# A change to a kernel

A Trainium2 kernel in raw Bass. Each change is traced through the code before it is run; then its result is given, and at the end why.

## The inputs

From the reference program:

~~~python
D_MODEL = 1024
BATCH = 1
SEQ = 256
DEPTH = 2
CTX_LEN = 256
GRID_W = 64
HEAD_DIM = 64
ROPE_THETA = 10000.0
EPS = 1e-6
NEG_INF = -1e30
D_FF = 2816
N_BRANCH = 4
BRANCH_W = 256
WA_Q_HEADS = 4
WA_KV_HEADS = 2
WA_WINDOW = 128
WA_BLOCK = 128
NA_HEADS = 4
NA_ROWS = 8
NA_COLS = 16
NA_QCOLS = 16
NA_KCOLS = 32
GA_Q_HEADS = 4
GA_KV_HEADS = 2
GA_BLOCK = 128
SSM_HEADS = 4
SSM_HEAD_DIM = 64
SSM_GROUPS = 2
SSM_STATE = 128
SSM_CONV = 5
SSM_CHUNK = 128
SSM_INNER = SSM_HEADS * SSM_HEAD_DIM
SSM_CONV_CH = SSM_INNER + 2 * SSM_GROUPS * SSM_STATE
IN_SIZES = (WA_Q_HEADS * HEAD_DIM, WA_KV_HEADS * HEAD_DIM, WA_KV_HEADS * HEAD_DIM,
            NA_HEADS * HEAD_DIM, NA_HEADS * HEAD_DIM, NA_HEADS * HEAD_DIM,
            GA_Q_HEADS * HEAD_DIM, GA_KV_HEADS * HEAD_DIM, GA_KV_HEADS * HEAD_DIM,
            SSM_INNER, SSM_CONV_CH, 2 * SSM_HEADS,
            N_BRANCH * D_MODEL)
kernel_name = 'hybrid_flow_backbone'
~~~

The reference program's inputs, by name, type and shape:

~~~text
x: float32 [1, 256, 1024]
c: float32 [1, 1024]
ctx: float32 [1, 256, 1024]
c_ctx: float32 [1024]
w_mod: float32 [2, 1024, 9216]
b_mod: float32 [2, 9216]
norm_ffn1: float32 [2, 1024]
ffn1_w_gate: float32 [2, 1024, 2816]
ffn1_w_up: float32 [2, 1024, 2816]
ffn1_w_down: float32 [2, 2816, 1024]
norm_mix: float32 [2, 1024]
w_in: float32 [2, 1024, 6920]
b_gate: float32 [2, 4096]
attn_sink: float32 [2, 4]
na_rpb: float32 [2, 4, 15, 31]
qk_norm_q: float32 [2, 64]
qk_norm_k: float32 [2, 64]
ssm_conv_w: float32 [2, 5, 768]
ssm_conv_b: float32 [2, 768]
ssm_dt_bias: float32 [2, 2, 4]
ssm_a_log: float32 [2, 2, 4]
ssm_d: float32 [2, 4]
ssm_norm: float32 [2, 256]
w_branch: float32 [2, 4, 256, 1024]
w_out: float32 [2, 1024, 1024]
norm_ffn2: float32 [2, 1024]
ffn2_w_gate: float32 [2, 1024, 2816]
ffn2_w_up: float32 [2, 1024, 2816]
ffn2_w_down: float32 [2, 2816, 1024]
final_norm: float32 [1024]
~~~

## The kernel

This version passes the check below. Parts that the changes do not touch are left out, as marked.

~~~python
from contextlib import ExitStack
import numpy as np
import concourse.bass as bass
from concourse import mybir
F32 = mybir.dt.float32
F32R = mybir.dt.float32r
ALU = mybir.AluOpType
ACT = mybir.ActivationFunctionType
AX_X = mybir.AxisListType.X
P = 128
LAYERS = 2
D = 1024
DC = D // P
LAT, CTX = 256, 256
TOK = LAT + CTX
FF = 2816
HD = 64
EPS = 1e-6
NEG = -1e30
BIG = 8.0
SCALE = HD ** -0.5
GRID_W, NA_ROWS, NA_COLS = 64, 8, 16
ROWS = LAT // GRID_W
CONV = 5
DT_COL = 2816
GATE_COL = DT_COL + 8
MOD_CHUNKS = 9 * DC
AQ, AK, AV, BQ, BK, BV, CQ, CK, CV, Z, XS, SB_, SC_ = 0, 2, 3, 4, 6, 8, 10, 12, 13, 14, 16, 18, 20
IN_CHUNKS = 22
QCHUNKS = [AQ, AQ + 1, BQ, BQ + 1, CQ, CQ + 1, Z, Z + 1]
KCHUNKS = [c for c in range(IN_CHUNKS) if c not in QCHUNKS]
VCHUNKS = [AV, BV, BV + 1, CV]
NORMED = [CQ, CQ + 1, CK]
ROTATED = [CQ, CQ + 1, CK, AQ, AQ + 1, AK]
SWAPPED = [AK, CK]
IN_ORDER = [XS, XS + 1, SB_, SB_ + 1, SC_, SC_ + 1, CQ, CQ + 1, CK, AQ, AQ + 1, AK, AV, BV, BV + 1, CV,
            Z, Z + 1, BQ, BQ + 1, BK, BK + 1]
PREP = {0: [("conv", 0)], 1: [("conv", 1)], 2: [("conv", 2)], 3: [("conv", 3)], 4: [("conv", 4)], 5: [("conv", 5)],
# ... lines 39 to 42 left out
V_BMOD, V_NORM, V_BGATE = 0, 72, 96
V_CONVW, V_CONVB, V_SNORM, V_QG, V_KG, V_FIN = 0, 30, 36, 38, 39, 40
PACK2 = 48
CONST_COLS = {}
# ... lines 47 to 52 left out
CONSTS = _at
FIRST_CONSTS = CONST_COLS["ones"][1]
def constants():
    c = np.zeros((P, CONSTS), np.float32)
    def put(name, a):
        lo, hi = CONST_COLS[name]
        c[:a.shape[0], lo:hi] = a
# ... lines 60 to 78 left out
    put("wmask", np.concatenate([np.where(np.abs(t * P + p - k) <= 128, 0.0, NEG) for t in range(2)], 1).astype(np.float32))
    qc, kc = p % GRID_W, k % GRID_W
    start = np.clip(qc - NA_COLS // 2, 0, GRID_W - NA_COLS)
    ok = (kc >= start) & (kc < start + NA_COLS)
    put("nvalid", np.where(ok, BIG, 0.0).astype(np.float32))
    put("nneg", np.where(ok, 0.0, NEG).astype(np.float32))
    pos = np.arange(LAT)
    axes = np.stack([pos // GRID_W, pos % GRID_W], 0).astype(np.float32)
    inv = (np.float32(1.0) / (np.float32(10000.0) ** (np.arange(HD // 4, dtype=np.float32) * np.float32(4.0) / np.float32(HD)))).astype(np.float32)
    ang = np.zeros((P, LAT), np.float32)
# ... lines 89 to 97 left out
class Signal:
    def __init__(self, nc, ctx, name, values, by=1):
        self.sem = ctx.enter_context(nc.semaphore(name))
        self.name, self.values, self.by, self.count = name, values, by, 0
    def done(self, ins, step=None):
        ins.then_inc(self.sem, self.by)
        self.count += self.by
        self.values[self.name, step] = self.count
    def mark(self, step):
        self.values[self.name, step] = self.count
    def wait(self, eng, step):
        eng.wait_ge(self.sem, self.values.get((self.name, step), self.by))
class Unit:
    def __init__(self, kind, rows, dmas):
        self.kind, self.rows, self.dmas = kind, rows, dmas
SLOTS = 4
SLOT_ROWS = 10
PARTS = [(0, 8), (8, 8), (16, 6)]
MOD_FIRST = 16
MOD_AT = {(0, 1, 0): (0, 16, 1), (0, 1, 1): (0, 32, 1), (0, 1, 2): (0, 48, 2),
          (0, 2, 0): (1, 0, 1), (0, 2, 1): (1, 16, 1), (0, 2, 2): (1, 32, 1),
          (1, 1, 0): (1, 44, 1), (1, 1, 2): (1, 60, 1)}
PORTIONS = {(0, "in"): (0, 2 * DC, (0,), ()), (0, "gate"): (2 * DC, 3 * DC, (), (0,)), (0, "rest"): (3 * DC, 9 * DC, (1, 2), (1, 2)),
# ... lines 121 to 123 left out
    def stage(name, n, kind, rows, dmas=1):
        first[name] = len(units)
        units.extend(Unit(kind, rows, dmas) for _ in range(n))
# ... lines 127 to 149 left out
def build(nc, values, x, c, ctx_tokens, c_ctx, w_mod, b_mod, norm_ffn1, ffn1_w_gate, ffn1_w_up, ffn1_w_down,
          norm_mix, w_in, b_gate, attn_sink, na_rpb, qk_norm_q, qk_norm_k, ssm_conv_w, ssm_conv_b, ssm_dt_bias,
          ssm_a_log, ssm_d, ssm_norm, w_branch, w_out, norm_ffn2, ffn2_w_gate, ffn2_w_up, ffn2_w_down, final_norm,
          consts, out):
# ... lines 154 to 156 left out
    with ExitStack() as ctx:
        def sb(name, shape, dt=F32, where=ctx):
            return where.enter_context(nc.sbuf_tensor(name, shape, dt))
        def signal(name, by=1):
            return Signal(nc, ctx, name, values, by)
        X = sb("X", [P, DC, TOK])
# ... lines 163 to 203 left out
        with ExitStack() as region:
            Q = sb("Q", [P, 8, TOK], F32, region)
            with ExitStack() as mixer:
                K = sb("K", [P, 14, TOK], F32, mixer)
# ... lines 208 to 219 left out
        bias_rows = nc.dram_tensor("bias_rows", (LAYERS, 4, 2 * ROWS - 1, GRID_W, P), F32, kind="Internal").ap()
        mod_rows = nc.dram_tensor("mod_rows", (LAYERS, 2, 4, MOD_CHUNKS * P), F32, kind="Internal").ap()
        bank = [ctx.enter_context(nc.psum_tensor(f"bank{b}", [P, TOK], F32)) for b in range(8)]
        def const(name):
            lo, hi = CONST_COLS[name]
            return cst[:, lo:hi]
        def chunk(c):
            return Q[:, QCHUNKS.index(c)] if c in QCHUNKS else K[:, KCHUNKS.index(c)]
        loaded = [ctx.enter_context(nc.semaphore(f"loaded{s}")) for s in range(SLOTS)]
        unit_done = ctx.enter_context(nc.semaphore("unit_done"))
        hi_made = ctx.enter_context(nc.semaphore("hi_made"))
        lo_made = ctx.enter_context(nc.semaphore("lo_made"))
        silu_done = ctx.enter_context(nc.semaphore("silu_done"))
        inner_made = ctx.enter_context(nc.semaphore("inner_made"))
        inner_hi_made = ctx.enter_context(nc.semaphore("inner_hi_made"))
        inner_lo_made = ctx.enter_context(nc.semaphore("inner_lo_made"))
        added = ctx.enter_context(nc.semaphore("added"))
        gate_done = ctx.enter_context(nc.semaphore("gate_done"))
        gated = ctx.enter_context(nc.semaphore("gated"))
        branch_added = ctx.enter_context(nc.semaphore("branch_added"))
        mod_copied = ctx.enter_context(nc.semaphore("mod_copied"))
        mod_stored = ctx.enter_context(nc.semaphore("mod_stored"))
        mod_loads = signal("mod_loads", 16)
        mod_turned = signal("mod_turned")
        start_loads = signal("start_loads", 16)
        const_loads = signal("const_loads", 16)
        cond_loads = signal("cond_loads", 16)
        pack_loads = signal("pack_loads", 16)
        layer_loads = signal("layer_loads", 16)
        bias_loads = signal("bias_loads", 16)
        rows_written = signal("rows_written", 16)
        out_stored = signal("out_stored", 16)
        pe_start = signal("pe_start")
# ... lines 253 to 304 left out
        def attention_tasks(last_layer):
            return [(br, h, st, qt) for br in range(3) for h in range(4) for st in range(1 if last_layer else 2) for qt in range(2)]
        SOURCES = (2, 3, 0, 1)
        def first_part(last_layer, t):
            per = 1 if last_layer else 2
            return t // per if t % per == 0 else None
        def second_part(last_layer, t):
            per = 1 if last_layer else 2
            return t // per if t % per == per - 1 else None
        def spread_head(slot):
            return slot // 5 if slot is not None and slot % 5 == 0 and slot < 20 else None
        def source_step(slot):
            if slot is None or slot < 0 or slot >= 20 or slot % 5 == 0:
                return None
            h, i = slot // 5, slot % 5 - 1
            return 4 * h + i, h, SOURCES[i]
        def behind(slot, lag):
            return None if slot is None else slot - lag
        def value_column(br, h):
            return (h // 2 * HD, P + h * HD, 3 * P + h // 2 * HD)[br]
        def dve_link(dve, ins):
            dve_chain.done(ins, dve_chain.count)
            dve.wait_ge(dve_chain.sem, dve_chain.count)
        def act_link(act, ins):
            act_chain.done(ins, act_chain.count)
            act.wait_ge(act_chain.sem, act_chain.count)
        block = ctx.enter_context(nc.Block())
        def tokens(l, name):
            return LAT if l == LAYERS - 1 and name in ("q", "merge", "ffn2") else TOK
        def in_tokens(l, c):
            return tokens(l, "q") if c in QCHUNKS or c >= SC_ else TOK
        def streams(n):
            return range(n // LAT)
# ... lines 338 to 350 left out
        COND_AT = 256 + 2 * PACK2
        def start_chunks(i):
            return range(2 * i, 2 * i + 2)
        TURN_AT = 5
        def next_norm(l, name):
            if name == (1, 2):
                return (l, "mix"), TOK
            if name == "out":
                return (l, 2), tokens(l, "ffn2")
            if name == (2, 2):
                return ((l + 1, 1), TOK) if l + 1 < LAYERS else (("final", 0), LAT)
            return None, 0
        n_roots = {next_norm(l, name)[0]: 3 * l + i for l in range(LAYERS) for i, name in enumerate([(1, 2), "out", (2, 2)])}
        def next_modulation(l, name, d):
            if (l, name, d) == (0, (1, 0), 0):
                return [(0, "gate")]
            if name == (1, 2) and d == TURN_AT:
                return [(l, "rest")]
            return [(l + 1, "in")] if name == (2, 2) and d == TURN_AT and l + 1 < LAYERS else []
        @block.sync
        def _(sp):
            def columns(w, l, col, rows=None, row0=0):
                v = w[l].rearrange("(c p) n -> p c n", p=P)
                if rows is not None:
                    v = v[:, row0:row0 + rows, :]
                return v[:, :, bass.ds(col, P)]
            def load(u, i, per, *sources):
                unit = units[u]
                if u >= SLOTS or not isinstance(i, int):
                    old = units[u - SLOTS + per[0]]
                    if old.kind == "mod":
                        sp.wait_ge(unit_done, u - SLOTS + 1 + i * per[0])
                    else:
                        sp.wait_ge(lo_made, old.product - per[1] + 1 + i * per[1])
                for rows, src in sources:
                    sp.dma_start(raw[unit.slot][:, rows[0]:rows[1], :], src).then_inc(loaded[unit.slot], 16)
            def stage(u0, n, source):
                for j in range(SLOTS):
                    load(u0 + j, 0, (0, 0), *source(j))
                turns = (n - SLOTS) // SLOTS
                if turns > 0:
                    with sp.Fori(1, turns + 1) as i:
                        for j in range(SLOTS):
                            load(u0 + j, i, (SLOTS, SLOTS), *source(i * SLOTS + j))
                for j in range(SLOTS * (turns + 1), n):
                    load(u0 + j, 0, (0, 0), *source(j))
            cond_loads.done(sp.dma_start(cond_in[0:DC, :], c.rearrange("a (r c) -> (a r) c", c=P)))
            cond_loads.done(sp.dma_start(cond_in[DC:2 * DC, :], c_ctx.rearrange("(r c) -> r c", c=P)), "all")
            for l in range(LAYERS):
                if l == 0:
                    stage(first["mod"], MOD_FIRST, lambda j: [((0, DC), columns(w_mod, 0, j * P))])
                for ffn in (1, 2):
                    wg, wu, wd = ffn_weights[ffn]
                    if ffn == 2:
# ... lines 405 to 407 left out
                        def merge_unit(k, d, i):
                            load(u0 + k, i, (SLOTS, SLOTS) if not isinstance(i, int) else (0, 0),
                                 ((0, DC), columns(w_in, l, GATE_COL + k * D + d * P)),
                                 ((DC, DC + 2), w_branch[l, k].rearrange("(c p) n -> p c n", p=P)[:, :, bass.ds(d * P, P)]))
                        for k in range(4):
                            merge_unit(k, 0, 0)
# ... lines 414 to 422 left out
                        def turn_loads(i, per):
                            for j in range(4):
                                for q in range(ahead):
                                    load(u0 + step * j + q, i, per, ((0, DC), columns(
                                        w_mod, extra[0], i * (4 * ahead * P) + (extra[1] + ahead * j + q) * P)))
                                load(u0 + step * j + step - 1, i, per,
                                     ((0, DC), columns((wg, wu)[j % 2], l, i * (2 * P) + (c0 + j // 2) * P)))
# ... lines 430 to 437 left out
        def split_hi(act, n, i=0, per=(0, 0)):
            if n >= len(product_units):
                return
            unit = units[product_units[n]]
            act.wait_ge(loaded[unit.slot], unit.loaded + i * (16 * unit.dmas * per[0] // SLOTS))
            if n >= 2:
                act.wait_ge(unit_done, product_units[n - 2] + 1 + i * per[0])
            act.activation(w_hi[n % 2][:, 0:unit.rows, :], raw[unit.slot][:, 0:unit.rows, :], ACT.Copy).then_inc(hi_made, 1)
        def split_lo(dve, n, i=0, per=(0, 0)):
            if n >= len(product_units):
                return
            unit = units[product_units[n]]
            dve.wait_ge(hi_made, n + 1 + i * per[1])
            dve.tensor_tensor(w_lo[n % 2][:, 0:unit.rows, :], raw[unit.slot][:, 0:unit.rows, :],
                              w_hi[n % 2][:, 0:unit.rows, :].bitcast(F32), ALU.subtract).then_inc(lo_made, 1)
        def turns(eng, n_turns, body):
            body(0)
            if n_turns > 2:
                with eng.Fori(1, n_turns - 1) as i:
                    body(i)
            if n_turns > 1:
                body(n_turns - 1)
        def at(u0, j, i, step=1):
            j = step * j + step - 1
            return (u0 + 4 * step * i + j, 0, (0, 0)) if isinstance(i, int) else (u0 + j, i, (4 * step, 4))
        def step_of(l, ffn, part):
            return 1 + MOD_AT[l, ffn, part][2] if (l, ffn, part) in MOD_AT else 1
# ... lines 465 to 470 left out
        portion_fours = {(0, "in"): MOD_FIRST // 4, (0, "gate"): mod_first[0, 1, 1], (0, "rest"): mod_first[0, 2, 0],
                         (1, "in"): mod_first[1, 1, 0], (1, "rest"): mod_first["end"]}
        @block.tensor
        def _(pe):
            def product(u, i, per, psum, rows, rhs, before=None, row0=0, signal_it=True):
# ... lines 476 to 487 left out
            def first_pair(a, b, n, key, between=None):
                for u, i, per in (a, b):
                    pe.wait_ge(lo_made, units[u].product + 1 + i * per[1])
                for step in range(DC + 2):
                    for which, ((u, _, _), k) in enumerate(((a, step), (b, step - 2))):
                        if not 0 <= k < DC:
                            continue
                        if which == 0:
                            h_made.wait(pe, (*key, k))
                        s = units[u].product % 2
                        psum, hi, lo = bank[which][:, 0:n], h_hi[:, k, 0:n], h_lo[:, k, 0:n]
                        pe.matmul(psum, w_hi[s][:, k, :], hi, start=(k == 0), stop=False)
                        pe.matmul(psum, w_hi[s][:, k, :], lo, start=False, stop=False)
                        mm = pe.matmul(psum, w_lo[s][:, k, :], hi, start=False, stop=(k == DC - 1))
                        if k == DC - 1:
                            mm.then_inc(unit_done, 1)
                            if which == 0 and between:
                                between()
            def h_rhs(n):
                return lambda k: (h_hi[:, k, 0:n], h_lo[:, k, 0:n])
            def sum_square(key, n, k):
                squares.wait(pe, (key, k))
                mm = pe.matmul(bank[6][:, 0:n], const("ones"), wa[:, k % 2, 0:n], start=(k == 0), stop=(k == DC - 1))
                sums.done(mm, (key, k))
            def modulation(u, i, per, j, m):
                unit = units[u]
                pe.wait_ge(loaded[unit.slot], unit.loaded + i * (16 * per[0] // SLOTS))
                if j == 0 and m is not None:
                    pe.wait_ge(mod_copied, m)
                for k in range(DC):
                    rows = slice(32 * (k % 4), 32 * (k % 4) + 32)
                    mm = pe.matmul(bank[7][rows, j * P:(j + 1) * P], cact[:, k, :], raw[unit.slot][:, k, :],
                                   start=(k < 4), stop=(k >= 4))
                mm.then_inc(unit_done, 1)
            def turn_modulation(l, portion):
                mod_loads.wait(pe, (l, portion))
                r0, r1, _, _ = PORTIONS[l, portion]
                n = r1 - r0
                pe.wait_ge(mod_copied, portion_fours[l, portion])
                for s in range(2):
                    for j in range(4):
                        mm = pe.matmul(bank[7][:, s * MOD_CHUNKS + r0:s * MOD_CHUNKS + r1], scores_flat[0:n, (4 * s + j) * P:(4 * s + j + 1) * P],
                                       const("ident")[0:n, 0:n], start=(j == 0), stop=(j == 3))
                mod_turned.done(mm, (l, portion))
# ... lines 532 to 559 left out
            def between(l, name, d):
                key, n = next_norm(l, name)
                if key and d > 0:
                    sum_square(key, n, d - 1)
                for args in next_modulation(l, name, d):
                    turn_modulation(*args)
                if key and d == DC - 1:
                    sum_square(key, n, d)
            def down(l, ffn, part, n):
                u0, a0 = first["down", l, ffn, part], add_first[l, (ffn, part)]
                rows = PARTS[part][1]
                last = inner_first[l, ffn, part] + rows
                for d in range(DC):
                    if a0 + d >= 2:
                        pe.wait_ge(added, a0 + d - 1)
                    product(u0 + d, 0, (0, 0), bank[4 + d % 2][:, 0:n], rows, lambda k: (inner_hi[:, k, 0:n], inner_lo[:, k, 0:n]),
                            (lambda k: pe.wait_ge(inner_lo_made, last - rows + k + 1)) if d == 0 else None)
                    between(l, (ffn, part), d)
            def prepare(l, step, i):
# ... lines 579 to 625 left out
                elif step == "cum":
                    prepared.wait(pe, (l, "tok", 0))
                    act_prepared.wait(pe, (l, "swap", 0))
                    for st in range(2):
                        n_mm = 0
                        for j in range(2):
                            for src, tri in ((tokf, "trif"), (tokb, "trib")):
                                strip = const(tri)[:, P - j * P:P - j * P + LAT]
                                mm = pe.matmul(bank[5][0:8, st * LAT:(st + 1) * LAT], src[:, 2 * st + j, :], strip,
                                               start=(n_mm == 0), stop=(n_mm == 3))
                                n_mm += 1
                elif step == "tot":
                    prepared.wait(pe, (l, "x", 0))
                    for j in range(2):
                        mm = pe.matmul(bank[6][:, 0:8], const("ones"), tok[:, 2 + j, 8:16], start=(j == 0), stop=(j == 1))
                elif step == "cumtok":
                    prepared.wait(pe, (l, "cum", 0))
                    for t in range(4):
                        mm = pe.transpose(bank[4][:, t * 8:t * 8 + 8], dt_t[:, t * P:(t + 1) * P], const("ident")[0:8, 0:8])
                else:
                    return
                prep_done.done(mm, (l, step, i))
            cond_loads.wait(pe, "all")
            const_loads.wait(pe, "first")
            pe_start.done(pe.transpose(bank[0][:, COND_AT:COND_AT + 2 * DC], cond_in[:, :], const("ident")[0:2 * DC, 0:2 * DC]), "cond")
            def turn_packs():
                start_loads.wait(pe, "all")
                for l in range(LAYERS):
                    pe.transpose(bank[0][:, l * P:(l + 1) * P], pack1[:, l, :], const("ident"))
                for l in range(LAYERS):
                    mm = pe.transpose(bank[0][:, 256 + l * PACK2:256 + (l + 1) * PACK2], pack2[:, l, :], const("ident")[0:PACK2, 0:PACK2])
                pe_start.done(mm, "packs")
            for l in range(LAYERS):
                last_layer = l == LAYERS - 1
                if l == 0:
                    cond_ready.wait(pe, "c")
                    cleared.wait(pe, "all")
                    for i in range(MOD_FIRST // 4):
                        for j in range(4):
                            modulation(*at(first["mod"], j, i), j, i or None)
                        if i == 1:
                            turn_packs()
                        for k in start_chunks(i):
                            if k == 0:
                                pack_loads.wait(pe, "all")
                            if k >= 3:
                                start_copied.wait(pe, ("x", k - 3))
                            for t in range(4):
                                mm = pe.transpose(bank[1 + k % 3][:, t * P:(t + 1) * P], x_in[:, t, k * P:(k + 1) * P], const("ident"))
                            pe_start.done(mm, ("x", k))
                            if k > 0:
                                sum_square((0, 1), TOK, k - 1)
                    sum_square((0, 1), TOK, DC - 1)
                    turn_modulation(0, "in")
                for part in range(len(PARTS)):
                    up(l, 1, part, TOK)
                    down(l, 1, part, TOK)
                u0 = first["in", l]
                for pos, c in enumerate(IN_ORDER):
                    if pos >= 4:
                        projected.wait(pe, (l, IN_ORDER[pos - 4]))
                    if pos == 0:
                        pe.wait_ge(inner_made, inner_first[l, 1, 2] + PARTS[2][1])
                        first_pair((u0, 0, (0, 0)), (u0 + 1, 0, (0, 0)), TOK, (l, "mix"))
                    if pos >= 2:
                        product(u0 + pos, 0, (0, 0), bank[pos % 4][:, 0:in_tokens(l, c)], DC, h_rhs(in_tokens(l, c)))
                    for step, i in PREP.get(pos, ()):
                        prepare(l, step, i)
                tasks = attention_tasks(last_layer)
                n_tasks = len(tasks)
                n = tokens(l, "q")
                def mix(job):
                    br, h, st, _ = tasks[2 * job]
                    if job >= 1:
                        y_stored.wait(pe, (l, job - 1))
                    turned_copied.wait(pe, (l, 2 * job + 1))
                    row = HD * (h % 2)
                    v0 = value_column(br, h)
                    tiles = range(4) if st == 0 else range(2, 4)
                    for t in tiles:
                        mm = pe.matmul(bank[4][row:row + HD, 0:LAT], v_tok[:, t, v0:v0 + HD], turned_probs[job % 2][:, t, :],
                                       start=(t == tiles[0]), stop=(t == tiles[-1]))
                    mixed.done(mm, (l, job))
                def spread_sums(h, r):
                    if h > 0 or r > 0:
                        spread.wait(pe, (l, h - 1 + r, 1 - r))
                    mm = pe.matmul(bank[6][:, :], const("sel")[0:8, (4 * r + h) * P:(4 * r + h + 1) * P], dt_t[:, :],
                                   start=True, stop=True)
                    cum_spread.done(mm, (l, h, r))
                for t in range(n_tasks + 5):
                    head = spread_head(first_part(last_layer, t))
                    if t == 0:
                        projected.wait(pe, (l, IN_ORDER[-1]))
                        act_prepared.wait(pe, (l, "swap", 0))
                        prepared.wait(pe, (l, "cumtok", 0))
                    if head is not None:
                        spread_sums(head, 0)
                    if t < n_tasks:
                        br, h, st, qt = tasks[t]
                        if t >= 2:
                            exped.wait(pe, (l, t - 2))
                        row = HD * (h % 2)
                        q = chunk((AQ, BQ, CQ)[br] + h // 2)[row:row + HD, st * LAT + qt * P:st * LAT + (qt + 1) * P]
                        if br == 1:
                            k = chunk(BK + h // 2)
                        elif h // 2 == h % 2:
                            k = chunk((AK, None, CK)[br])
                        else:
                            k = k_swap[:, br // 2]
                        keys = slice(0, TOK) if st == 0 else slice(LAT, TOK)
                        mm = pe.matmul(bank[t % 2][:, 0:TOK - keys.start], q, k[row:row + HD, keys], start=True, stop=True)
                        scored.done(mm, (l, t))
                    if 2 <= t < n_tasks + 2:
                        s = t - 2
                        if s >= 2:
                            turned_copied.wait(pe, (l, s - 2))
                        normalised.wait(pe, (l, s))
                        for kt in range(4 if tasks[s][2] == 0 else 2):
                            mm = pe.transpose(bank[2 + s % 2][:, kt * P:(kt + 1) * P], probs[:, s % 2, kt * P:(kt + 1) * P], const("ident"))
                        turned.done(mm, (l, s))
                    if t % 2 == 0 and 0 <= (t - 4) // 2 < n_tasks // 2:
                        mix((t - 4) // 2)
                    slot = second_part(last_layer, t)
                    head = spread_head(slot)
                    if head is not None:
# ... lines 751 to 761 left out
                    if found:
# ... lines 763 to 766 left out
                        weighed.wait(pe, (l, step))
                        row = HD * (h % 2)
                        mm = pe.matmul(bank[7][row:row + HD, 0:nn], x_tok[:, s, h * HD:(h + 1) * HD], weighed_by[step % 2][:, 0:nn],
                                       start=(step % 4 == 0), stop=(step % 4 == 3))
                        ssm_done.done(mm, (l, step))
# ... lines 772 to 814 left out
        def _(act):
            def square(key, n, k):
                if k >= 2:
                    sums.wait(act, (key, k - 2))
                squares.done(act.activation(wa[:, k % 2, 0:n], X[:, k, 0:n], ACT.Square), (key, k))
            def root(key, psum_signal, step, psum, dst, scale):
                psum_signal.wait(act, step)
                roots.done(act.activation(dst, psum, ACT.Sqrt, bias=eps_col[0:psum.shape[0], 0:1], scale=scale), key)
            def norm_block(l, which, n, mod_i):
                root((l, which), sums, ((l, which), DC - 1), bank[6][:, 0:n], rstd[:, 0:n], 1.0 / D)
                vectors.wait(act, (l, "in" if mod_i == 0 else "rest"))
                for k in range(DC):
                    normed.wait(act, (l, which, k))
                    for st in streams(n):
                        cols = slice(st * LAT, (st + 1) * LAT)
                        ins = act.activation(h_hi[:, k, cols], wa[:, k % 2, cols], ACT.Identity,
                                             bias=mod[:, 3 * mod_i * DC + k, st:st + 1])
                    h_hi_made.done(ins, (l, which, k))
            def up(l, ffn, part, n):
# ... lines 834 to 836 left out
                def body(i):
                    straight = isinstance(i, int)
                    for j in range(4):
# ... lines 840 to 850 left out
                        if j % 2 == 1:
                            act.wait_ge(inner_made, i * 2 + (c + 1))
                            act.activation(inner_hi[:, bass.ds(i * 2 + j // 2, 1), 0:n], wb[:, (j // 2) % 2:(j // 2) % 2 + 1, 0:n],
                                           ACT.Copy).then_inc(inner_hi_made, 1)
                turns(act, PARTS[part][1] // 2, body)
            def copy_modulation(done, m):
                act.wait_ge(unit_done, done)
                if not (isinstance(m, int) and m == 0):
                    act.wait_ge(mod_stored, m * 32)
                act.activation(mod_row[:, :], bank[7][:, :], ACT.Copy).then_inc(mod_copied, 1)
            def block_splits(l, name, u0):
                key, n = next_norm(l, name)
                for d in range(DC):
                    if key and d == 0:
                        act.activation(early_root[:, n_roots[key]:n_roots[key] + 1], eps_col[:, 0:1], ACT.Sqrt)
                    split_hi(act, units[u0].product + d + 2)
                    if key:
                        act.wait_ge(added, add_first[l, name] + d + 1)
                        square(key, n, d)
            def prepare(l, step, i):
# ... lines 871 to 892 left out
                elif step == "dt":
# ... lines 894 to 899 left out
                    soft.done(act.activation(da_t[:, :], dt_t[:, :], ACT.Ln, bias=const("ones")[0:8, 0:1]), (l, "dt"))
            const_loads.done(act.dma_start(cst[:, 0:FIRST_CONSTS], consts[:, 0:FIRST_CONSTS]), "first")
            pack_loads.done(act.dma_start(x_in[:, 0:2, :], x[0].rearrange("(t p) d -> p t d", p=P)))
            pack_loads.done(act.dma_start(x_in[:, 2:4, :], ctx_tokens[0].rearrange("(t p) d -> p t d", p=P)), "all")
            start_loads.done(act.dma_start(pack1[0:MOD_CHUNKS, :, :], b_mod.rearrange("l (r c) -> r l c", c=P)))
            for n, w in enumerate((norm_ffn1, norm_mix, norm_ffn2)):
# ... lines 906 to 917 left out
            for l in range(LAYERS):
                start_loads.done(act.dma_start(pack2[V_FIN:V_FIN + DC, l, :], final_norm.rearrange("(r c) -> r c", c=P)))
            start_loads.mark("all")
            cleared.wait(act, "all")
            pe_start.wait(act, "cond")
            for st in range(2):
                cond_ready.done(act.activation(cact[:, :, st], bank[0][:, COND_AT + st * DC:COND_AT + (st + 1) * DC], ACT.Silu), "c")
            for l in range(LAYERS):
                last_layer = l == LAYERS - 1
                if l == 0:
                    for i in range(MOD_FIRST // 4):
# ... lines 929 to 934 left out
                        for k in start_chunks(i):
# ... lines 936 to 938 left out
                            square((0, 1), TOK, k)
                    const_loads.done(act.dma_start(cst[:, FIRST_CONSTS:CONSTS], consts[:, FIRST_CONSTS:CONSTS]), "all")
                    for s in range(2):
                        split_hi(act, s)
# ... lines 943 to 950 left out
                for pos, c in enumerate(IN_ORDER):
                    n = in_tokens(l, c)
                    split_hi(act, units[u0 + pos].product + 2)
                    act.wait_ge(unit_done, u0 + pos + 1)
                    src = bank[pos % 4][:, 0:n]
                    if XS <= c < XS + 6:
                        i = c - XS
                        if i >= 2:
                            convolved.wait(act, (l, i - 2))
                        else:
                            pads_cleared.wait(act, l)
                        ins = act.activation(padded[i % 2][:, 0:n // LAT, 2:2 + LAT], src.rearrange("p (s t) -> p s t", t=LAT), ACT.Copy)
                    else:
                        ins = act.activation(chunk(c)[:, 0:n], src, ACT.Silu if c in (Z, Z + 1) else ACT.Copy)
                    projected.done(ins, (l, c))
                    for step, i in PREP.get(pos, ()):
# ... lines 967 to 970 left out
                def store_y(job):
                    br, h, st, _ = tasks[2 * job]
                    row = HD * (h % 2)
                    mixed.wait(act, (l, job))
                    y_stored.done(act.activation(chunk((AQ, BQ, CQ)[br] + h // 2)[row:row + HD, st * LAT:(st + 1) * LAT],
                                                 bank[4][row:row + HD, 0:LAT], ACT.Copy), (l, job))
                def copy_spread(h, r):
                    cum_spread.wait(act, (l, h, r))
                    if h > 0:
                        decay_arg.wait(act, (l, 4 * h - 1, r))
                    spread.done(act.activation(wa[:, r, :], bank[6][:, :], ACT.Copy), (l, h, r))
# ... lines 982 to 1045 left out
                def merge_turn(d):
                    straight = isinstance(d, int)
                    for k in range(4):
                        _, ii, per = at(u0, k, d)
                        split_hi(act, n0 + k + 2 + (4 * d if straight else 0), ii, per)
                        act.wait_ge(unit_done, u0 + k + 1 + d * 4)
                        if not (straight and d == 0 and k < 2):
                            act.wait_ge(gated, d * 4 + (g0 + k - 1))
                        act.activation(wa[:, k % 2, 0:n], bank[k][:, 0:n], ACT.Sigmoid,
                                       bias=vec1[:, l, bass.ds(d + (V_BGATE + k * DC), 1)]).then_inc(gate_done, 1)
                turns(act, DC, merge_turn)
                for k in range(DC):
# ... lines 1058 to 1074 left out
        def _(dve):
            def link(ins):
                dve_link(dve, ins)
            def split_h(key, n, source, k):
                h_hi_made.wait(dve, (*key, k))
                h_made.done(dve.tensor_tensor(h_lo[:, k, 0:n], source, h_hi[:, k, 0:n].bitcast(F32), ALU.subtract), (*key, k))
# ... lines 1081 to 1104 left out
            def up(l, ffn, part, n):
# ... lines 1106 to 1108 left out
                def body(i):
                    straight = isinstance(i, int)
                    for j in range(4):
# ... lines 1112 to 1121 left out
                        if j % 2 == 1:
                            dve.wait_ge(inner_hi_made, i * 2 + (c + 1))
                            at_chunk = bass.ds(i * 2 + j // 2, 1)
                            dve.tensor_tensor(inner_lo[:, at_chunk, 0:n], wb[:, b:b + 1, 0:n],
                                              inner_hi[:, at_chunk, 0:n].bitcast(F32), ALU.subtract).then_inc(inner_lo_made, 1)
                turns(dve, PARTS[part][1] // 2, body)
            def add_block(l, name, u0, n, gate_i):
                for d in range(DC):
                    split_lo(dve, units[u0 + d].product + 2)
                    for args in next_modulation(l, name, d):
                        modulation_vectors(*args)
                    dve.wait_ge(unit_done, u0 + d + 1)
                    for st in streams(n):
                        cols = slice(st * LAT, (st + 1) * LAT)
                        ins = dve.scalar_tensor_tensor(out=X[:, d, cols], in0=bank[4 + d % 2][:, cols], scalar=gatev[:, gate_i, d, st:st + 1],
                                                       in1=X[:, d, cols], op0=ALU.mult, op1=ALU.add)
                    ins.then_inc(added, 1)
# ... lines 1139 to 1155 left out
            def prepare(l, step, i):
                if step in ("v", "rope", "x", "tok", "cum", "tot", "cumtok"):
                    prep_done.wait(dve, (l, step, i))
                if step == "conv":
# ... lines 1160 to 1164 left out
                    for j in range(CONV):
                        src = padded[i % 2][:, 0:nn // LAT, j:j + LAT]
                        w = vec2[:, l, V_CONVW + 6 * j + i:V_CONVW + 6 * j + i + 1]
                        if j == 0:
                            ins = dve.tensor_scalar(acc, src, w, None, ALU.mult)
                        else:
                            ins = dve.scalar_tensor_tensor(out=acc, in0=src, scalar=w, in1=acc, op0=ALU.mult, op1=ALU.add)
                        if j < CONV - 1:
                            link(ins)
# ... lines 1174 to 1209 left out
                elif step == "cumtok":
# ... lines 1211 to 1213 left out
                    prepared.done(ins, (l, "cumtok", 0))
            start_loads.wait(dve, "all")
            for l in range(LAYERS):
                for g in range(2):
# ... lines 1218 to 1222 left out
            for l in range(LAYERS):
# ... lines 1224 to 1320 left out
                y_made.wait(dve, (l, 7))
                u0 = first["merge", l]
                n0, g0 = units[u0].product, l * 4 * DC
                def merge_turn(d):
                    straight = isinstance(d, int)
                    for k in range(4):
                        _, ii, per = at(u0, k, d)
                        split_lo(dve, n0 + k + 2 + (4 * d if straight else 0), ii, per)
                        dve.wait_ge(unit_done, u0 + k + 1 + d * 4)
                        dve.wait_ge(gate_done, d * 4 + (g0 + k + 1))
                        merged = Q[:, bass.ds(d, 1), 0:nq]
                        work = wb[:, k % 2:k % 2 + 1, 0:nq]
                        branch = bank[4 + k][:, 0:nq].unsqueeze(1)
                        gate = wa[:, k % 2:k % 2 + 1, 0:nq]
                        if k == 1 and not (straight and d == 0):
                            dve.wait_ge(branch_added, d * 3 + 3 * l * DC)
                        dve.tensor_tensor(merged if k == 0 else work, gate, branch, ALU.mult).then_inc(gated, 1)
                        if k > 0:
                            dve.wait_ge(gated, d * 4 + (g0 + k + 1))
                            if k > 1:
                                dve.wait_ge(branch_added, d * 3 + (3 * l * DC + k - 1))
                            dve.tensor_tensor(merged, merged, work, ALU.add).then_inc(branch_added, 1)
                turns(dve, DC, merge_turn)
                for k in range(DC):
                    split_h((l, "merged"), nq, Q[:, k, 0:nq], k)
                add_block(l, "out", first["out", l], nq, 1)
                n = tokens(l, "ffn2")
                norm_block(l, 2, n, 2)
                for part in range(len(PARTS)):
                    up(l, 2, part, n)
                    add_block(l, (2, part), first["down", l, 2, part], n, 2)
            roots.wait(dve, "final")
            link(dve.reciprocal(rstd[:, 0:LAT], rstd[:, 0:LAT]))
            for k in range(DC):
                normed.done(dve.scalar_tensor_tensor(out=X[:, k, 0:LAT], in0=X[:, k, 0:LAT], scalar=vec2[:, 0, V_FIN + k:V_FIN + k + 1],
                                                     in1=rstd[:, 0:LAT], op0=ALU.mult, op1=ALU.mult), ("final", k))
        @block.gpsimd
        def _(pool):
            pool.memset(eps_col[:, :], EPS)
            pool.memset(tokf[:, :, :], 0.0)
            pool.memset(tokb[:, :, :], 0.0)
            cleared.done(pool.memset(cact[:, :, :], 0.0), "all")
            def store_modulation(l, chunk0, m):
                pool.wait_ge(mod_copied, m + 1)
                for s in range(2):
                    pool.dma_start(mod_rows[l, s, :, bass.ds(chunk0 * P, 4 * P)], mod_row[s::32, :]).then_inc(mod_stored, 16)
            def load_modulation(l, portion):
                pool.wait_ge(mod_stored, 32 * portion_fours[l, portion])
                r0, r1, _, _ = PORTIONS[l, portion]
                if portion != "in":
                    mod_turned.wait(pool, (l, "gate" if (l, portion) == (0, "rest") else "in"))
                elif l > 0:
                    y_made.wait(pool, (l - 1, 7))
                mod_loads.done(pool.dma_start(scores_flat[0:r1 - r0, :].rearrange("r (q c) -> r q c", c=P),
                                              mod_rows[l].rearrange("s j (r c) -> r (s j) c", c=P)[r0:r1]), (l, portion))
            def small_loads(l):
                if l > 0:
                    y_made.wait(pool, (l - 1, 7))
                layer_loads.done(pool.dma_start(sink8[:, :], attn_sink[l:l + 1, :].to_broadcast([P, 4])))
                layer_loads.done(pool.dma_start(dtv[:, 0:1], ssm_dt_bias[l].rearrange("a (b o) -> (a b) o", o=1)))
                layer_loads.done(pool.dma_start(dtv[:, 1:2], ssm_a_log[l].rearrange("a (b o) -> (a b) o", o=1)))
                layer_loads.done(pool.dma_start(wdt_raw[:, :, :], w_in[l].rearrange("(c p) n -> p c n", p=P)[:, :, DT_COL:GATE_COL]), l)
                if l == 0:
                    rows_written.wait(pool, "all")
                for h in range(4):
                    for qr in range(ROWS):
                        t, a = qr // 2, qr % 2
                        src = bass.AP(bias_rows.tensor, bias_rows[l, h, ROWS - 1 - qr, 0, NA_COLS - 1:NA_COLS].offset,
                                      [[P - 1, GRID_W], [GRID_W * P, ROWS], [1, GRID_W]])
                        bias_loads.done(pool.dma_start(
                            nbias[a * GRID_W:(a + 1) * GRID_W, h, t, :].rearrange("p (r c) -> p r c", r=ROWS), src), l)
            for l in range(LAYERS):
                for h in range(4):
                    row = na_rpb[l, h, NA_ROWS - ROWS, 0:1]
                    src = bass.AP(row.tensor, row.offset, [[2 * NA_COLS - 1, 2 * ROWS - 1], [0, GRID_W], [1, P]])
                    rows_written.done(pool.dma_start(bias_rows[l, h], src), "all")
            def neighbourhood_bias(l):
                const_loads.wait(pool, "all")
                bias_loads.wait(pool, l)
                tiles = [(h, t) for h in range(4) for t in range(2)]
                for h, t in tiles:
                    pool_chain.done(pool.tensor_tensor(nbias[:, h, t, :], nbias[:, h, t, :], const("nvalid"), ALU.mult), (l, h, t))
                for h, t in tiles:
                    pool_chain.wait(pool, (l, h, t))
                    bias_ready.done(pool.tensor_tensor(nbias[:, h, t, :], nbias[:, h, t, :], const("nneg"), ALU.add), l)
            small_loads(0)
            with pool.Fori(0, MOD_FIRST // 4) as i:
                store_modulation(0, i * 4, i)
            load_modulation(0, "in")
            for key in sorted(MOD_AT):
                l, chunk0, ahead = MOD_AT[key]
                if key == (0, 1, 1):
                    load_modulation(0, "gate")
                    neighbourhood_bias(0)
                if key == (0, 2, 0):
                    load_modulation(0, "rest")
                if key == (1, 1, 0):
                    load_modulation(1, "in")
                    small_loads(1)
                    neighbourhood_bias(1)
                m0 = mod_first[key]
                with pool.Fori(0, PARTS[key[2]][1] // 2 * ahead) as i:
                    store_modulation(l, i * 4 + chunk0, i + m0)
            load_modulation(1, "rest")
_INS = ['x', 'c', 'ctx', 'c_ctx', 'w_mod', 'b_mod', 'norm_ffn1', 'ffn1_w_gate', 'ffn1_w_up', 'ffn1_w_down',
        'norm_mix', 'w_in', 'b_gate', 'attn_sink', 'na_rpb', 'qk_norm_q', 'qk_norm_k', 'ssm_conv_w', 'ssm_conv_b',
        'ssm_dt_bias', 'ssm_a_log', 'ssm_d', 'ssm_norm', 'w_branch', 'w_out', 'norm_ffn2', 'ffn2_w_gate',
        'ffn2_w_up', 'ffn2_w_down', 'final_norm']
_OUTS = [((1, LAT, D), 'float32')]
def kernel(**inputs):
    import numpy as _np
    import concourse.bacc as _bacc
    from concourse import mybir as _mybir
    from concourse.bass_utils import run_bass_kernel_spmd as _run
    arrays = {f"in_{name}_dram": _np.ascontiguousarray(inputs[name]) for name in _INS}
    arrays["in_consts_dram"] = constants()
    values = {}
    for _ in range(2):
        nc = _bacc.Bacc("TRN2", target_bir_lowering=False, num_devices=1)
        args = [nc.dram_tensor(n, a.shape, _mybir.dt.from_np(a.dtype), kind="ExternalInput").ap() for n, a in arrays.items()]
        for i, (shape, dtype) in enumerate(_OUTS):
            args.append(nc.dram_tensor(f"out_{i}_dram", shape, _mybir.dt.from_np(_np.dtype(dtype)), kind="ExternalOutput").ap())
        build(nc, values, *args)
    r = _run(nc, [arrays], core_ids=[0])
    return r.results[0]["out_0_dram"]
~~~

## The check

Each version is built for the chip and then run in the instruction-level simulator with its race detector on. The run must end, and the outputs must be finite and agree with the reference within bounds. A version can fail by a data race, a semaphore race, a deadlock, NaN or inf, wrong values, a read of memory that it has not written, or a refusal by the build. The simulator fills memory that was never written with NaN and refuses most reads of bytes that still belong to an earlier tile.

## Change 1, to the kernel above

~~~diff
--- before.py
+++ after.py
@@ -685,6 +685,7 @@
                     if pos >= 4:
                         projected.wait(pe, (l, IN_ORDER[pos - 4]))
                     if pos == 0:
+                        const_loads.wait(pe, "all")
                         pe.wait_ge(inner_made, inner_first[l, 1, 2] + PARTS[2][1])
                         first_pair((u0, 0, (0, 0)), (u0 + 1, 0, (0, 0)), TOK, (l, "mix"))
                     if pos >= 2:
@@ -1380,6 +1381,8 @@
                 layer_loads.done(pool.dma_start(dtv[:, 0:1], ssm_dt_bias[l].rearrange("a (b o) -> (a b) o", o=1)))
                 layer_loads.done(pool.dma_start(dtv[:, 1:2], ssm_a_log[l].rearrange("a (b o) -> (a b) o", o=1)))
                 layer_loads.done(pool.dma_start(wdt_raw[:, :, :], w_in[l].rearrange("(c p) n -> p c n", p=P)[:, :, DT_COL:GATE_COL]), l)
+            def neighbourhood_bias(l):
+                const_loads.wait(pool, "all")
                 if l == 0:
                     rows_written.wait(pool, "all")
                 for h in range(4):
@@ -1389,13 +1392,6 @@
                                       [[P - 1, GRID_W], [GRID_W * P, ROWS], [1, GRID_W]])
                         bias_loads.done(pool.dma_start(
                             nbias[a * GRID_W:(a + 1) * GRID_W, h, t, :].rearrange("p (r c) -> p r c", r=ROWS), src), l)
-            for l in range(LAYERS):
-                for h in range(4):
-                    row = na_rpb[l, h, NA_ROWS - ROWS, 0:1]
-                    src = bass.AP(row.tensor, row.offset, [[2 * NA_COLS - 1, 2 * ROWS - 1], [0, GRID_W], [1, P]])
-                    rows_written.done(pool.dma_start(bias_rows[l, h], src), "all")
-            def neighbourhood_bias(l):
-                const_loads.wait(pool, "all")
                 bias_loads.wait(pool, l)
                 tiles = [(h, t) for h in range(4) for t in range(2)]
                 for h, t in tiles:
@@ -1407,21 +1403,26 @@
             with pool.Fori(0, MOD_FIRST // 4) as i:
                 store_modulation(0, i * 4, i)
             load_modulation(0, "in")
+            for l in range(LAYERS):
+                for h in range(4):
+                    row = na_rpb[l, h, NA_ROWS - ROWS, 0:1]
+                    src = bass.AP(row.tensor, row.offset, [[2 * NA_COLS - 1, 2 * ROWS - 1], [0, GRID_W], [1, P]])
+                    rows_written.done(pool.dma_start(bias_rows[l, h], src), "all")
             for key in sorted(MOD_AT):
                 l, chunk0, ahead = MOD_AT[key]
                 if key == (0, 1, 1):
                     load_modulation(0, "gate")
-                    neighbourhood_bias(0)
                 if key == (0, 2, 0):
                     load_modulation(0, "rest")
+                    neighbourhood_bias(0)
                 if key == (1, 1, 0):
                     load_modulation(1, "in")
                     small_loads(1)
-                    neighbourhood_bias(1)
                 m0 = mod_first[key]
                 with pool.Fori(0, PARTS[key[2]][1] // 2 * ahead) as i:
                     store_modulation(l, i * 4 + chunk0, i + m0)
             load_modulation(1, "rest")
+            neighbourhood_bias(1)
 _INS = ['x', 'c', 'ctx', 'c_ctx', 'w_mod', 'b_mod', 'norm_ffn1', 'ffn1_w_gate', 'ffn1_w_up', 'ffn1_w_down',
         'norm_mix', 'w_in', 'b_gate', 'attn_sink', 'na_rpb', 'qk_norm_q', 'qk_norm_k', 'ssm_conv_w', 'ssm_conv_b',
         'ssm_dt_bias', 'ssm_a_log', 'ssm_d', 'ssm_norm', 'w_branch', 'w_out', 'norm_ffn2', 'ffn2_w_gate',
~~~

### Trace

1. Hunks in order.
   - PE gets `const_loads.wait(pe, "all")` at `pos == 0` of the in projection, in both layers.
   - `small_loads(l)` now ends after the `wdt_raw` load. The `rows_written` wait and the `nbias` gathers (semaphore `bias_loads`) move into `neighbourhood_bias(l)`, after its `const_loads` wait.
   - The DRAM writes to `bias_rows` (semaphore `rows_written`) move from before `small_loads(0)` to after `load_modulation(0, "in")`.
   - `neighbourhood_bias(0)` moves from key (0,1,1) to key (0,2,0), after the "rest" load.
   - `neighbourhood_bias(1)` moves from key (1,1,0) to the end, after `load_modulation(1, "rest")`.

2. `bias_rows`, write before read. The writes are 2 layers x 4 heads = 8 DMAs, so `rows_written` "all" = 128. The wait runs for `l == 0` only. Do the layer 1 gathers lack one? Pool itself waited for 128, which covers both layers' writes, and issues layer 1's gathers later on its own stream. The Trainium skill's DMA page says queue order does not order dependent DMAs but the full semaphore count does; the full count is waited for before any gather.

3. `bias_loads` counts. Each layer has 4 heads x ROWS = 4, so 16 DMAs and 256. Layer 0 waits 256 with only its own in flight; layer 1's increments start after that and its wait is 512. No wait can be met by a different mix of increments. The values come from the second build pass, in which both keys are known.

4. `nbias` life. Before, layer 0's bytes were filled at the start and kept to the attention, through FFN 1. Now they are filled at some later point of that interval, so no buffer sharing those bytes gains an overlap. For layer 1, the readers in layer 0's attention must be finished: `small_loads(1)` keeps `y_made.wait(pool, (l - 1, 7))` and still precedes `neighbourhood_bias(1)` on Pool. The removed block took no such wait away.

5. Can Pool be too late for layer 0 and close a cycle? Before `neighbourhood_bias(0)` Pool runs the loops of (0,1,0), (0,1,1), (0,1,2): 4, 4 and 3*2 = 6 turns, all fed by FFN 1 of layer 0. Then `load_modulation(0, "rest")` waits for `mod_stored` of those fours and for `mod_turned` (0,"gate"), which PE issues in `down(0,1,0)` at d = 0. Nothing there needs attention. The loop of (0,2,0), which needs FFN 2, comes after the bias work. That closes the cycle question for layer 0.

6. Layer 1. Pool's last loop is (1,1,2): 6/2*1 = 3 turns, chunks 60 to 72, fed by FFN 1 part 2. The (1,1,0) loop has 4 turns, chunks 44 to 60. `load_modulation(1, "rest")` waits for `mod_first["end"]` fours and `mod_turned` (1,"in"), done in layer 0's `(2, 2)` block at `TURN_AT`. The bias work then needs only constants and gathers. The attention of layer 1 comes later, so Pool reaches it.

7. Ordering lost with the move. Formerly Pool's wait for all constants stood before the loop of (0,1,1), whose `mod_stored` gates ACT's `copy_modulation`, so every engine was behind the constants by the end of FFN 1. Now that Pool wait comes after (0,1,2). Does a reader of the later columns (`trif`, `sel`, rotation tables) lose its order? PE now waits before `first_pair`, whose `unit_done` gates ACT (`act.wait_ge(unit_done, u0 + pos + 1)`), whose `projected` feeds the preparation. DVE preparation waits for `prep_done` from PE for most steps, and "conv" uses `vec2` only in its printed lines. The bodies of prepare are partly left out; any work on projected data sits behind PE's wait.

8. Readers before pos 0 use `ident` and `ones` in the printed lines; `FIRST_CONSTS` ends at `ones`, and PE waited "first". ACT issues "all" in layer 0's modulation section, before FFN 1, with no wait on PE's projection, so the new PE wait is satisfiable. In layer 1 it is already met.

9. Pool's own reads: `nvalid` and `nneg` follow `const_loads.wait(pool, "all")`, and `pool_chain` orders multiply before add per tile. Operands are SBUF fp32, legal for GpSimd. The consumer's wait on `bias_ready` is left out; its count is still 8 per layer.

10. `scores_flat` loads keep their waits and relative order; `bias_rows` writes touch DRAM only. No new space.

11. Ranking: no fault found. The riskiest access is the read of late constants in layer 0's preparation, closed by `const_loads.wait(pe, "all")`; the late `nbias` fill rests on the unseen `bias_ready` wait. The version is expected to pass.

Verdict before the run: it passes the check (chance of passing: 88 in 100).

### Result

The version passed the check.

## Why change 1 passed

A near version produced NaN or inf:

~~~text
NonfiniteError: mod_rows has 16384 nan elements, 33.33333333333333%
~~~

From that version to this one (the hunks that bear on the fault; 3 others are left out):

~~~diff
--- before.py
+++ after.py
@@ -1399,28 +1400,28 @@
                     pool_chain.wait(pool, (l, h, t))
                     bias_ready.done(pool.tensor_tensor(nbias[:, h, t, :], nbias[:, h, t, :], const("nneg"), ALU.add), l)
+            small_loads(0)
             with pool.Fori(0, MOD_FIRST // 4) as i:
                 store_modulation(0, i * 4, i)
             load_modulation(0, "in")
+            for l in range(LAYERS):
+                for h in range(4):
+                    row = na_rpb[l, h, NA_ROWS - ROWS, 0:1]
+                    src = bass.AP(row.tensor, row.offset, [[2 * NA_COLS - 1, 2 * ROWS - 1], [0, GRID_W], [1, P]])
+                    rows_written.done(pool.dma_start(bias_rows[l, h], src), "all")
             for key in sorted(MOD_AT):
                 l, chunk0, ahead = MOD_AT[key]
                 if key == (0, 1, 1):
                     load_modulation(0, "gate")
-                    for l in range(LAYERS):
-                        for h in range(4):
-                            row = na_rpb[l, h, NA_ROWS - ROWS, 0:1]
-                            src = bass.AP(row.tensor, row.offset, [[2 * NA_COLS - 1, 2 * ROWS - 1], [0, GRID_W], [1, P]])
-                            rows_written.done(pool.dma_start(bias_rows[l, h], src), "all")
-                    small_loads(0)
-                    neighbourhood_bias(0)
                 if key == (0, 2, 0):
                     load_modulation(0, "rest")
+                    neighbourhood_bias(0)
                 if key == (1, 1, 0):
                     load_modulation(1, "in")
                     small_loads(1)
-                    neighbourhood_bias(1)
                 m0 = mod_first[key]
                 with pool.Fori(0, PARTS[key[2]][1] // 2 * ahead) as i:
                     store_modulation(l, i * 4 + chunk0, i + m0)
             load_modulation(1, "rest")
+            neighbourhood_bias(1)
 _INS = ['x', 'c', 'ctx', 'c_ctx', 'w_mod', 'b_mod', 'norm_ffn1', 'ffn1_w_gate', 'ffn1_w_up', 'ffn1_w_down',
         'norm_mix', 'w_in', 'b_gate', 'attn_sink', 'na_rpb', 'qk_norm_q', 'qk_norm_k', 'ssm_conv_w', 'ssm_conv_b',
~~~

The easiest break is the placement of `for l in range(LAYERS):` around the `bias_rows` writes. It shares the name `l` with the Pool loop over `sorted(MOD_AT)`. Here it runs before that loop, and `l, chunk0, ahead = MOD_AT[key]` rebinds `l` at each key, so `store_modulation(l, i * 4 + chunk0, i + m0)` gets the right layer. The parameters `l` of the helper functions are local.

The near version had the loop inside `if key == (0, 1, 1):`, after the unpacking. It left `l` at 1, and the stores of that key went to `mod_rows[1]`. The key's entry is `(0, 32, 1)` with 8 // 2 * 1 = 4 turns, hence chunks 32 to 47 of layer 0 were never written. The "rest" portion reads chunks 24 to 71. Missing are 16 x 128 x 2 x 4 = 16384 elements out of 48 x 128 x 8 = 49152, which is 33.33%, exactly the message. The semaphore counts stayed right, so no wait could catch it. The rule is Python name binding, read in the code; the message confirms it.

The moved gathers still follow `rows_written.wait(pool, "all")`, and the later constants wait is backed by `const_loads.wait(pe, "all")`.

On a chip. No chip run of this version is shown, and a pass in the simulator leaves that open.

The trace in hindsight. The forecast was right. Steps 2, 5, 7 and 8 carried it: the full `rows_written` count of 128 before any gather, no cycle through Pool, and the new PE wait for the constants. Recounted: 8 row DMAs give 128, 16 gathers give 256 and then 512, and the loops have 4, 4, 6 and later 4 and 3 turns. The trace never asked what the moved `for l in range(LAYERS)` does to `l` in the loop over keys, which is the risk the near version exposes. Steps 7 and 9 rested partly on left-out lines, the bodies of `prepare` and the consumer's wait on `bias_ready`; the pass settles both for the simulator only.

To carry over. When a block with its own `for l in ...` is moved near or into a builder loop that also uses `l`, check which value later calls such as `store_modulation(l, ...)` receive, since semaphore counts stay right while the address is wrong.
